# A change to a kernel

A Trainium2 kernel in Tile. Each change is traced through the code before it is run; then its result is given, and at the end why.

## The inputs

From the reference program:

~~~python
D_MODEL = 1024
BATCH = 1
SEQ = 256
DEPTH = 2
HEAD_DIM = 64
FOX_HEADS = 8
FOX_WIDTH = FOX_HEADS * HEAD_DIM
DIFF_HEADS = 4
DIFF_QK_WIDTH = DIFF_HEADS * 2 * HEAD_DIM
DIFF_V_DIM = 2 * HEAD_DIM
DIFF_V_WIDTH = DIFF_HEADS * DIFF_V_DIM
IN_SPLIT_SIZES = (FOX_WIDTH, FOX_WIDTH, FOX_WIDTH, FOX_HEADS, DIFF_QK_WIDTH, DIFF_QK_WIDTH, DIFF_V_WIDTH, D_MODEL, D_MODEL)
IN_SPLIT_POINTS = tuple(int(p) for p in np.cumsum(IN_SPLIT_SIZES)[:-1])
N_IN = int(sum(IN_SPLIT_SIZES))
FOX_V_OFFSET = 2 * FOX_WIDTH
DIFF_V_OFFSET = 3 * FOX_WIDTH + FOX_HEADS + 2 * DIFF_QK_WIDTH
BLOCK_Q = 128
REL_BUCKETS = 32
REL_MAX_DISTANCE = 128
FGATE_BIAS_INIT = 3.0
D_FF = 2816
N_EXPERTS = 8
TOP_K = 2
D_FF_EXPERT = 3584
LN_EPS = 1e-5
SUBLN_EPS = 1e-5
DEEPNORM_ALPHA = (2.0 * DEPTH) ** 0.25
DEEPNORM_BETA = (8.0 * DEPTH) ** -0.25
N_DENSE = (DEPTH + 1) // 2
N_MOE = DEPTH // 2
kernel_name = 'hybrid_fox_diffattn_deepnorm_moe'
~~~

The reference program's inputs, by name, type and shape:

~~~text
x: float32 [1, 256, 1024]
ln_in_g: float32 [1024]
ln_in_b: float32 [1024]
w_in: float32 [2, 1024, 5128]
b_fgate: float32 [2, 8]
lam_q1: float32 [2, 64]
lam_k1: float32 [2, 64]
lam_q2: float32 [2, 64]
lam_k2: float32 [2, 64]
subln_g: float32 [2, 128]
w_branch_fox: float32 [2, 512, 1024]
w_branch_diff: float32 [2, 512, 1024]
w_out: float32 [2, 1024, 1024]
ln_mix_g: float32 [2, 1024]
ln_mix_b: float32 [2, 1024]
rel_bias: float32 [32, 4]
w_ffn_gate_up: float32 [1, 1024, 5632]
w_ffn_down: float32 [1, 2816, 1024]
w_router: float32 [1, 1024, 8]
w_expert_gate_up: float32 [1, 8, 1024, 7168]
w_expert_down: float32 [1, 8, 3584, 1024]
ln_ffn_g: float32 [2, 1024]
ln_ffn_b: float32 [2, 1024]
~~~

## The kernel

This version passes the check below. Parts that the changes do not touch are left out, as marked.

~~~python
import math
from contextlib import ExitStack
import numpy as np
import concourse.bass as bass
from concourse import mybir
F32 = mybir.dt.float32
F32R = mybir.dt.float32r
BF = mybir.dt.bfloat16
I32 = mybir.dt.int32
AF = mybir.ActivationFunctionType
OP = mybir.AluOpType
AX = mybir.AxisListType.X
D = 1024
S = 256
DEPTH = 2
KT = D // 128
FOX = 512
D_FF = 2816
FK = D_FF // 128
NE = 8
FE = 3584
ALPHA = (2.0 * DEPTH) ** 0.25
EPS = 1e-5
BIG = -1e30
C_FQ, C_FK, C_FV, C_FG = 0, 512, 1024, 1536
C_DQ, C_DK, C_DV, C_GA, C_GB = 1544, 2056, 2568, 3080, 4104
PW = 2048
FIXED = 7
# ... lines 29 to 36 stand in the diff
    dist = 255 - j
    n = np.maximum(dist, 0)
    large = 16 + (np.log(np.maximum(n, 1) / 16.0) / math.log(8.0) * 16.0).astype(np.int64)
    bucket = np.where(n < 16, n, np.minimum(large, 31))
    band = np.zeros((36, 384), np.float32)
    band[bucket, j] = (dist >= 0).astype(np.float32)
    band[32:36] = np.where(dist >= 0, 0.0, BIG).astype(np.float32)
    rows = np.zeros((128, 30), np.float32)
    rows[0:8, 0] = 1.0
    rows[8:16, 1] = 1.0
    rows[16:32, 2] = -1.0
    rows[16:24, 3] = 1.0
    rows[24:32, 4] = 1.0
    rows[0:16, 5] = 1.0
    for r in range(32):
        rows[r, 6 + (r % 2) * 4 + (r % 8) // 2] = 1.0
    rows[:, 14:22] = [7, 6, 5, 4, 3, 2, 1, 0]
    rows[:, 14 + FIXED] = -16.0 * S
    rows[:, 22:30] = SLOTS
    return band, rows
class Slot:
    def __init__(self, raw, size, load):
        self.raw, self.size, self.part = raw, size, {"h": [], "l": []}
        self.load = load
# ... lines 61 to 64 left out
class Packed:
    half = [slice(0, 64), slice(64, 128)]
    def __init__(self, body, name, place, slots, room, gates, acc, banks, rides=False):
        self.b, self.nc, self.rides = body, body.nc, rides
        self.name, self.place, self.slots, self.room = name, place, slots, room
        self.gates, self.acc = gates, acc
        self.bank, self.out_bank = banks
        self.parts = 128 // slots
        self.gate, self.hid = {}, {}
    def times(self, outs, x, w, first, last):
        return [(out, x, w.at("r", a, n), first, last) for out, a, n in outs]
    def go(self, products, loads):
        if self.rides:
            self.b.beside.append((products, loads))
        else:
            self.b.together(products, loads)
# ... lines 81 to 84 left out
    def up(self, p, ks, ws):
# ... lines 86 to 89 left out
        products = []
        for k, w in zip(ks, ws):
            for bk, (base, n) in zip(self.up_banks, cuts):
                outs = [(bk[self.slots * q:self.slots * (q + 1), :n], base + q * n, n) for q in range(self.parts)]
                products += self.times(outs, self.b.got[self.name][0](k), w, k == 0, k == KT - 1)
        self.go(products, [w.load for w in ws])
# ... lines 96 to 98 left out
    def up_end(self, p, bks, cuts):
        pool, _, _, gtag, gbufs = self.room
        for i, (bk, (base, n)) in enumerate(zip(bks, cuts)):
            if p % 2 == 0:
                self.gate[i] = pool.tile([128, 512], F32, name="gsilu", tag=gtag, bufs=gbufs)[:, :n]
                self.nc.scalar.activation(self.gate[i], bk[:, :n], AF.Silu)
            else:
                r = self.b.row_tile("rows")[:, :n]
                self.nc.vector.tensor_mul(r, bk[:, :n], self.gate[i])
                row = 512 * (WIDE[p][0] - 7) + base
                self.turn(r, slice(0, 128), n, [(row + q * n, q) for q in range(self.parts)])
    def turn(self, r, rows, n, places):
        tag, bufs = self.room[1:3]
        s = n // 128
        def f():
            tb = self.b.tp_bank()
# ... lines 115 to 124 left out
    def up_pair(self, c, k0, w):
        if k0 == 0:
            self.up_bank = self.bank()
        products = []
        for k in range(2):
            outs = [(self.up_bank[self.half[h ^ (c >= 6)]], 1024 * k + 512 * h, 512) for h in range(2)]
            products += self.times(outs, self.b.got[self.name][0](k0 + k), w, k0 + k == 0, k0 + k == KT - 1)
        self.go(products, [w.load])
        if k0 + 2 == KT:
            x = self.up_bank
            self.b.settling.append(lambda: self.pair_end(c, x))
    def pair_end(self, c, b):
        nc, half, (pool, _, _, gtag, gbufs) = self.nc, self.half, self.room
        if c < 8:
            s = pool.tile([128, 512], F32, name="gsilu", tag=gtag, bufs=gbufs)
            if c < 6:
                self.gate[c] = self.gate[c + 1] = s
                nc.scalar.activation(s, b, AF.Silu)
            else:
                self.gate[6] = s
                nc.scalar.activation(s[half[0]], b[half[1]], AF.Silu)
        if c >= 6:
            chunks = [(0, 0)] if c == 6 else [(c - 7, 1), (c - 6, 0)]
            r = self.b.row_tile("rows")
            for i, h in chunks:
                nc.vector.tensor_mul(r[half[h]], b[half[h]], self.gate[i][half[h]])
            self.turn(r, half[0] if c == 6 else slice(0, 128), 512, [(512 * i, h) for i, h in chunks])
    def downs(self):
        if self.parts == 2:
            groups = [(512 * i, 4) for i in range(4)] + [(3072, 2), (3328, 2), (2048, 4), (2560, 4)]
            return [[(r, s, j), (r, s, j + 1)] for r, s in groups for j in range(0, s, 2)]
        out = [[(512 * i, 4, j), (512 * i, 4, j + 1)] for i in range(4) for j in (0, 2)]
        for r in (2048, 2816):
            out += [[(r, 3, 0), (r, 3, 1)], [(r, 3, 2), (r + 384, 3, 2)], [(r + 384, 3, 0), (r + 384, 3, 1)]]
        return out
    def down(self, keys, w, first, last):
        if first:
            self.dn = self.bank()
        products = []
        if self.parts == 2:
            for i, (r, _, j) in enumerate(keys):
                outs = [(self.dn[self.half[h]], 1024 * i + 512 * h, 512) for h in range(2)]
                products += self.times(outs, self.hid[r, j], w, first and i == 0, last and i == 1)
        else:
            for h in range(2):
                for i, (r, _, j) in enumerate(keys):
# ... lines 171 to 209 stand in the diff
        self.b.split(*y, self.dn)
        def f():
            back = [[self.b.got[self.name][1][half[h], t * 128:(t + 1) * 128] for t in range(2)] for h in range(2)]
            for t in range(2):
                bks = [self.out_bank() for _ in half]
                self.b.in_turn([(bk, back[h][t], y[i][half[h]], i == 0, i == 1) for i in range(2) for h, bk in enumerate(bks)])
                for h, bk in enumerate(bks):
                    cs = slice(h * 512, h * 512 + 512)
                    nc.vector.scalar_tensor_tensor(self.acc[t][:, cs], bk, self.gates[t][:, self.place:self.place + 1], self.acc[t][:, cs],
                                                   op0=OP.mult, op1=OP.add)
        self.b.later_on(f)
class Body:
    def __init__(self, ctx, tc, a):
        self.tc, self.nc, self.a = tc, tc.nc, a
        self.const = ctx.enter_context(tc.tile_pool(name="const", bufs=1))
        self.keep = ctx.enter_context(tc.tile_pool(name="keep", bufs=2))
        self.dram = ctx.enter_context(tc.tile_pool(name="scr", bufs=1, space=bass.MemoryType.DRAM))
    def bank(self, tag, bufs):
        return self.ps.tile([128, 512], F32, name=tag, tag=tag, bufs=bufs)
    def side(self, ctx, name):
        return ctx.enter_context(self.tc.tile_pool(name=name, bufs=1, side="right", reuse_waits="tile"))
# ... lines 231 to 233 left out
    def mm_bank(self):
        return self.bank("mm", self.nb["mm"])
    def tp_bank(self):
        return self.bank("tp", self.nb["tp"])
    def aux_bank(self):
        return self.bank("aux", self.nb["aux"])
    def o_bank(self):
        return self.bank("o", self.nb["o"])
    def mm(self, out, lhsT, rhs, start, stop):
        self.made = self.nc.tensor.matmul(out, lhsT, rhs, start=start, stop=stop)
    def keep_busy(self, n, bank, behind=None):
        with ExitStack() as ctx:
            if behind:
                ctx.enter_context(self.tc.issue_after(behind.ins))
            for _ in range(n):
                self.mm(bank, self.onesb, self.onesb[:, None, :].to_broadcast([128, 4, 128]), True, True)
    def gran(self, name, dt=F32):
        return self.gp.tile([128, 1024], dt, name=name, tag="g", bufs=self.ng)
    def hgran(self, name, dt=F32):
        return self.wk.tile([128, 1024], dt, name=name, tag="hT", bufs=2)
    def hrow(self, name, dt=F32):
        return self.keep.tile([128, D], dt, name=name, tag="h", bufs=4)
    def weights_in(self, ctx, name, slots, size, parts, part):
        def pool(x):
            return ctx.enter_context(self.tc.tile_pool(name=name + x, bufs=1, reuse_waits="tile"))
        self.raws, self.parts = (slots, size), (parts, parts, part)
        self.one_raw, self.loads = None, 0
# ... lines 261 to 265 left out
    def raw(self):
        n, size = self.raws
# ... lines 268 to 273 left out
    def load(self, src):
        A, B = src.shape[1], src.shape[2]
        n, size = A * B, min(A * B, self.raws[1])
# ... lines 277 to 285 left out
    def piece(self, src, behind=None):
        A, B = src.shape[1], src.shape[2]
        raws = self.load(src)
        each = A * B // 2
        out, made = [], []
        for i in range(A * B // each):
            made.append([x.tile([128, self.parts[2]], F32R, name=p, tag=p, bufs=n) for p, n, x in zip(("whi", "wlo"), self.parts, (self.hi, self.pp))])
# ... lines 293 to 307 left out
    def slot(self, src, split=False):
        m, n = src.shape[1:]
        raw = self.raw()
        self.loaded = self.nc.sync.dma_start(raw[:, :m * n].rearrange("p (a b) -> p a b", b=n), src)
        w = Slot(raw, m * n, self.loaded)
        if split:
            for a in range(0, w.size, 1024):
                n = min(1024, w.size - a)
                both = [pool.tile([128, 1024], F32R, name="w" + p, tag="w" + p, bufs=4) for p, pool in (("hi", self.pp), ("lo", self.wp))]
                for p, x in zip("hl", both):
                    w.part[p].append(x)
                self.parted = self.split(both[0][:, :n], both[1][:, :n], raw[:, a:a + n])
        return w
# ... lines 321 to 334 left out
    def feat_wide(self, out, xT, k0, w, c0):
        both = xT[2]
# ... lines 337 to 340 left out
    def summed(self, out, bank, scale=1.0):
        x = self.wk.tile([128, 512], F32, name="sums", tag="sums", bufs=2)
        self.nc.scalar.activation(x, bank, AF.Copy, scale=scale)
# ... lines 344 to 361 left out
    def stream(self, name):
        both = [self.wk.tile([128, 4, 2, 256], F32R, name=f"{name}{half}", tag="hT", bufs=2) for half in range(2)]
# ... lines 364 to 376 left out
    def put_T_first(self, parts, src, tt):
# ... lines 378 to 382 left out
        first = self.nc.scalar.activation(cut[0], b3, AF.Copy)
# ... lines 384 to 389 left out
        for _ in range(3):
# ... lines 391 to 408 left out
    def ln_tile(self):
        return self.keep.tile([128, 2, 6], F32, name="ln_st", bufs=4)
    def ln_stats(self, r, st, hf):
        self.nc.vector.bn_stats(out=st[:, hf], in_=r[:, hf * 512:(hf + 1) * 512])
# ... lines 413 to 419 left out
        for _ in range(3):
# ... lines 421 to 431 left out
    def ln_apply(self, r, scale, gb, then):
        nc = self.nc
        mv, rstd = scale
        for hf in range(2):
            cs = slice(hf * 512, hf * 512 + 512)
# ... lines 437 to 449 left out
        gb = self.spread()
        self.keep_busy(3, idle, self.made)
        def pattern(name, shape, dt, base_val, cmp, fill, base, step, mult, tag=None, home=None):
# ... lines 453 to 455 left out
                x = (home or c).tile(shape, dt, name=name, **({"bufs": 1} if home else {}))
# ... lines 457 to 460 left out
        self.ident = pattern("ident", [128, 128], F32, 0.0, OP.not_equal, 1.0, 0, -1, 1)
# ... lines 462 to 493 left out
        self.rows = c.tile([128, 30], F32, name="rows")
# ... lines 495 to 498 left out
        gb = []
# ... lines 500 to 512 left out
        far = self.wk.tile([128, 512], F32, name="far", tag="p", bufs=2)
# ... lines 514 to 523 left out
        hi = self.at.tile([128, 4, 256], F32R, name="bias_h", bufs=1)
        lo = self.at.tile([128, 4, 256], F32R, name="bias_l", bufs=1)
# ... lines 526 to 747 left out
        gate = {}
        for nm, c0 in (("a", C_GA), ("b", C_GB)):
# ... lines 750 to 761 left out
        beside(fox(), (z for part in (proj("dk", C_DK, 1.0), proj("dq", C_DQ, 0.125), values()) for z in part), 0)
        beside(diff(), (z for i in range(4) for z in gating(i)), 0)
# ... lines 764 to 794 left out
        both = self.wk.tile([128, 512], F32, name="wrb", tag="p", bufs=2)[:, :128].rearrange("p (k i e) -> p k i e", i=2, e=8)
# ... lines 796 to 807 left out
    def out_norm(self, h, xT, w, nk, g, b, routed=False):
        gb = self.gb_load(g, b, (self.wk, "gb", 4))
        first = nk % 4
# ... lines 811 to 813 left out
        st = [self.ln_tile() for _ in range(2)]
# ... lines 815 to 818 left out
        def go(i, hf, t, part=None):
            k0, n = cuts[i]
            a, z = (0, n) if part is None else (part * n // 2, (part + 1) * n // 2)
            if i + a == 0:
                ps[t, hf] = self.aux_bank() if hf else self.mm_bank()
            last = k0 + z == nk
            self.tok(ps[t, hf], xT, k0 + a, pcs[i, hf][a:z], t, 0, 512, i + a == 0, last)
            if last:
                cs = slice(hf * 512, hf * 512 + 512)
                with self.tc.high_priority():
                    self.nc.vector.scalar_tensor_tensor(r[t][:, cs], h[t][:, cs], ALPHA, ps[t, hf], op0=OP.mult, op1=OP.add)
                    self.ln_stats(r[t], st[t], hf)
# ... lines 831 to 889 left out
        with self.tc.high_priority():
            self.hold = norm(0, self.ln_scale(st[0]))
            scale = self.ln_scale(st[1])
        self.first, self.late = None, self.hold
        norm(1, scale)
        return r, out[1]
    def ffn(self, xT):
# ... lines 897 to 899 left out
        for i in range(11):
# ... lines 901 to 906 left out
            if i == 0:
                pcs = [self.piece(w[:, :, c0:c0 + 256], self.hold if c0 else None) for c0 in (0, D_FF)]
                for t in range(2):
# ... lines 910 to 912 left out
                    s = self.wk.tile([128, 512], F32, name="silu", tag="p", bufs=2)
                    nc.scalar.activation(s[:, :256], b[:, :256], AF.Silu)
                    nc.vector.tensor_mul(s[:, :256], s[:, :256], b[:, 256:])
                    tb = self.tp_bank()
# ... lines 917 to 921 left out
            s, u = (self.wk.tile([128, 512], F32, name=x, tag=y, bufs=2) for x, y in (("silu", "p"), ("up", "p2")))
# ... lines 923 to 931 left out
            cs = slice((i % 2) * 512, (i % 2) * 512 + 512)
# ... lines 933 to 939 left out
    def route(self, lg):
        nc = self.nc
        V = nc.vector
        def small(name, shape, dt=F32):
# ... lines 944 to 968 left out
        place = small("place", [128, 8])
        V.tensor_reduce(place, cmp, axis=AX, op=OP.add)
        at = small("at", [128, 8, 8])
# ... lines 972 to 979 left out
        eid = by_place("eid", self.iota[:, 0:8])
        eidi = small("eidi", [128, 8], I32)
# ... lines 982 to 990 left out
        both = small("pos_t", [128, 2, 8, 8])
# ... lines 992 to 994 left out
        V.tensor_reduce(pos, both, axis=AX, op=OP.add)
# ... lines 996 to 1010 left out
        gates = [by_place(f"gate{t}", comb[:, t]) for t in range(2)]
# ... lines 1012 to 1014 left out
        overi = small("overi", [128, 8], I32)
# ... lines 1016 to 1020 left out
        yield gates, overi, mxi
    def one_hots(self, hot, wants):
        for t in range(2):
            at = 0
            for _, place, first, w in wants:
                x = self.nc.vector.tensor_scalar(hot[:, t, at:at + w], self.iota[:, first:first + w], self.pos[t][:, place:place + 1],
# ... lines 1027 to 1029 left out
    def gather(self, h, wants, bank, hot=None):
        self.flush()
        nc = self.nc
        W = sum(x[3] for x in wants)
        whole = hot is not None
        if not whole:
            hot = self.row_tile("hot")[:, :2 * W].rearrange("p (t s) -> p t s", s=W)
            self.one_hots(hot, wants)
        xs, cols, at = [], [], 0
        for name, place, first, w in wants:
            cols.append(slice(at, at + w))
            at += w
            if w == 128:
                xs.append([self.hgran("x" + p, F32R).rearrange("p (k s) -> p k s", s=128) for p in "hl"])
            else:
                xs.append(self.wk.tile([128, 8, w], F32, name="xs", tag=f"xs{name}", bufs=1))
        each = min(512 // W, 4)
        groups = [[k0, min(each, KT - k0), None] for k0 in range(0, KT, each)]
        for go in [groups] if whole else [[x] for x in groups]:
            for t in range(2):
                for x in go:
                    k0, n, bk = x
                    if t == 0:
                        x[2] = bk = bank()
                    for i in range(n):
                        self.mm(bk[:, i * W:(i + 1) * W], h[t][:, (k0 + i) * 128:(k0 + i + 1) * 128], hot[:, t],
                                t + i == 0, t == 1 and i == n - 1)
            for k0, n, bk in go:
                self.gathered(xs, wants, cols, bk, k0, n, W)
        for x, (name, place, first, w), cs in zip(xs, wants, cols):
            tb = self.tp_bank()
            rows = [hot[:, t, cs] for t in range(2)]
            if w < 128:
                many = self.row_tile("many")
                for t in range(2):
                    rows[t] = many[:, t * 128:(t + 1) * 128]
                    nc.vector.tensor_copy(rows[t].rearrange("p (a s) -> p a s", s=w),
# ... lines 1067 to 1072 stand in the diff
            else:
                back = self.wk.tile([128, 256], F32R, name="back", tag=f"back{name}", bufs=1)
                get = lambda kt, x=x: x[:, kt]
            nc.scalar.activation(back, tb[:, :256], AF.Copy)
            self.got[name] = get, back
    def gathered(self, xs, wants, cols, bk, k0, n, W):
        b3 = bk[:, :n * W].rearrange("p (k s) -> p k s", s=W)
        for x, (_, _, _, w), cs in zip(xs, wants, cols):
            if isinstance(x, list):
                self.split(*(y[:, k0:k0 + n] for y in x), b3[:, :, cs])
            else:
                self.nc.scalar.activation(x[:, k0:k0 + n], b3[:, :, cs], AF.Copy)
    def tile_mm(self, outs, x, w, flats, first, last):
        for n, out in enumerate(outs):
            for i, act in enumerate(x):
                for j, part in ((0, "h"), (1, "h")):
                    self.mm(out, act[j], w.at(part, flats[i] + n * 512, 512), first and i + j == 0, False)
        for n, out in enumerate(outs):
            for i, act in enumerate(x):
                self.mm(out, act[0], w.at("l", flats[i] + n * 512, 512), False, last and i == len(x) - 1)
    def together(self, products=(), loads=()):
        products, loads = list(products), list(loads)
        for p, l in self.beside:
            products += p
            loads += l
        self.beside = []
        if products:
            self.in_turn(products, loads)
    def settle(self):
        old, self.settling = self.settling, []
        for f in old:
            f()
    def in_turn(self, products, after=()):
        made = []
        for x in products:
            self.mm(*x)
            made.append(self.made.ins)
        for x in after:
            self.behind(made[0], x.ins, mybir.DependencyClass.Sync)
        for x, y in zip(made, made[1:]):
            self.behind(y, x, mybir.DependencyClass.NoSync)
    def behind(self, ins, other, kind):
        self.tc.add_manual_dep(ins, other.name, mybir.DependencyInfo(kind, mybir.DependencyReason.DATA), reason="order")
    def row_tile(self, name, dt=F32):
        return self.pk.tile([128, 512], dt, name=name, tag="rows", bufs=self.nrows)
    def later_on(self, f):
        self.put_off.append(f)
    def flush(self):
        old, self.put_off = self.put_off, []
        for f in old:
            f()
# ... lines 1124 to 1130 left out
    def job(self, wg, wd, name, side, gates, place, acc, banks):
        nc = self.nc
        gate, hid, dn = {}, {}, {}
        bank, out_bank = banks
        def hidden(i, s, bk):
            nc.vector.tensor_mul(s, s, bk)
            def f():
                tb = self.tp_bank()
# ... lines 1139 to 1148 left out
        def settled(chunks, bks):
            for i, bk in zip(chunks, bks):
                if i < 7:
                    gate[i] = self.pp.tile([128, 512], F32, name="silu", tag="silu", bufs=4)
# ... lines 1153 to 1155 left out
        def pair(c):
            for k0 in range(0, KT, 2):
                w = self.slot(wg(k0, 2, 512 * c, 1024), True)
                if k0 == 0:
                    bks = [bank() for _ in range(2)]
# ... lines 1161 to 1166 left out
        def wide(c, m):
            for k in range(KT):
                w = self.slot(wg(k, 1, 512 * c, 512 * m), True)
                if k == 0:
                    bks = [bank() for _ in range(m)]
# ... lines 1172 to 1176 left out
        def down(i, j):
            first, last = i + j == 0, i == 6 and j == 2
            keys = [(512 * i, 4, j), (512 * i, 4, j + 1)]
            w = self.slot(wd(keys), True)
            if first:
                dn.update((hf, bank()) for hf in range(2))
            self.tile_mm([dn[hf] for hf in range(2)], [hid[i, j], hid[i, j + 1]], w, (0, 1024), first, last)
            if side:
                side.go(side.down(keys, w, first, last), [w.load])
                if last:
                    self.settling.append(side.end)
            self.step()
        def end():
            ys = []
            for hf in range(2):
                y = [self.pp.tile([128, 512], F32R, name="y", tag="silu", bufs=4) for _ in range(2)]
                self.split(*y, dn[hf])
                ys.append(y)
            def f():
                for hf, y in enumerate(ys):
                    cs = slice(hf * 512, hf * 512 + 512)
                    for t in range(2):
                        bk = out_bank()
                        for i, part in enumerate(y):
                            self.mm(bk, self.got[name][1][:, t * 128:(t + 1) * 128], part, i == 0, i == 1)
                        nc.vector.scalar_tensor_tensor(acc[t][:, cs], bk, gates[t][:, place:place + 1], acc[t][:, cs],
                                                       op0=OP.mult, op1=OP.add)
# ... lines 1204 to 1210 left out
                    yield from wide(c, m)
        def downs():
            for i in range(7):
                for j in (0, 2):
                    down(i, j)
                    if i == 6 and j == 2:
                        end()
                    yield 1
        return ups(), downs()
    wanted = [("7", 7, 0, 32), ("0", 0, 0, 128), ("far", 0, 128, 64)]
    def plain_job(self, wg, wd, tile, tail, ready=()):
        def ups():
            for p, (c, m) in enumerate(WIDE):
                for k in range(0, KT, 2):
                    ks = (k, k + 1)
                    tile.up(p, ks, [ready[p, i] if (p, i) in ready else self.slot(wg(i, 1, 512 * c, 512 * m)) for i in ks])
                    self.flush()
                    self.settle()
# ... lines 1229 to 1252 stand in the diff
        first, routing = routing
        nc, a, tc = self.nc, self.a, self.tc
        wg = a["w_expert_gate_up"][0]
        wd = a["w_expert_down"][0]
        def weights(e):
            sg = wg[bass.ds(e, 1)].rearrange("o (k p) n -> p (o k) n", p=128)
            sd = wd[bass.ds(e, 1)]
            def down(keys, c0=0, n=D):
                (r, s, j), (r1, _, j1) = keys[0], keys[-1]
                if r1 == r:
                    return sd[:, r:r + 128 * s].rearrange("o (p s) n -> p (o s) n", s=s)[:, j:j1 + 1, c0:c0 + n]
                return sd[:, r:r1 + 128 * s].rearrange("o (g p s) n -> p (o g) s n", p=128, s=s)[:, :, j, c0:c0 + n]
            return lambda k0, nk, c0, n: sg[:, k0:k0 + nk, c0:c0 + n], down
        self.banks(ctx, "experts_ps", mm=4, tp=2, aux=2)
        pool = self.pk = self.wk
        self.ahead(self.wp, "raw", RING, self.tiles[:2 * KT - AHEAD] + self.tiles[2 * KT:RING + AHEAD])
        eidi = next(routing)
        self.put_off, self.nrows = [], 5
# ... lines 1271 to 1287 stand in the diff
                    if place == 0:
                        side = Packed(self, "far", 0, 64, (self.pp, "far", 4, "gfar", 3), gates, acc, banks, rides=True)
                    up, down = self.job(*weights(eid[place]), name, side, gates, place, acc, banks)
                else:
                    tile = Packed(self, name, place, SLOTS[place], (pool, "near", 4, "gsilu", 3), gates, acc, banks)
                    up, down = self.plain_job(*weights(eid[place]), tile, place == places[-1], self.ready if place == 7 else ())
                yield from up
                for n, z in enumerate(down):
                    if n == 4 and k + 1 < len(places) and places[k + 1] in groups:
                        self.gather(h, groups[places[k + 1]], self.tp_bank)
                    yield z
        def merge(x, y, parts, lead):
            i = j = 0
            ends = [(sum(p[0] for p in parts[:n + 1]), sum(p[1] for p in parts[:n + 1])) for n in range(len(parts))]
            at = (0, 0)
            for n, (ex, ey) in enumerate(ends):
                ly = ey - (lead if n == len(ends) - 1 else 0)
                while i < ex or j < ey:
                    if i < ex and (i - at[0]) * (ly - at[1]) <= (j - at[1]) * (ex - at[0]):
                        i += 1
                        yield next(x)
                    else:
                        j += 1
                        yield next(y)
                at = ex, ey
        big = chain((0, 1, 2), (self.mm_bank, self.tp_bank))
        small = chain((7, 6, 5, 4, 3), (self.aux_bank, self.tp_bank))
        self.gather(h, self.wanted[:1], self.mm_bank, first[:, :, :32])
        def both_chains():
            for i in range(KT):
                if i == 4:
                    self.gather(h, self.wanted[1:], self.mm_bank, first[:, :, 32:])
                yield next(small)
            self.front.close()
            self.pp = self.side(self.later, "parts")
            yield from merge(big, small, MERGE, 8)
        for n, z in enumerate(both_chains()):
# ... lines 1325 to 1344 stand in the diff
                self.later_on(spreads.pop(0))
            if n == 14:
                with tc.issue_after(self.parted[0].ins):
                    for t in range(2):
                        acc.append(self.hrow(f"acc{t}"))
                        nc.scalar.activation(acc[t], h[t], AF.Copy, scale=ALPHA)
        cells = [(t, hf, slice(hf * 512, hf * 512 + 512)) for t in range(2) for hf in range(2)]
        with tc.manual_schedule(engines={mybir.EngineType.DVE}):
            mvs = []
            for st in self.last_st:
                mv = self.keep.tile([128, 2], F32, name="ln_mv")
                nc.vector.bn_aggr(out=mv, in_=st)
                mvs.append(mv)
            ves = [self.keep.tile([128, 1], F32, name="ln_ve") for _ in mvs]
            for mv, ve in zip(mvs, ves):
                nc.vector.tensor_scalar(ve, mv[:, 1:2], EPS, None, op0=OP.add)
            todo = list(cells)
# ... lines 1362 to 1368 stand in the diff
    def spread_rows(self, g, b):
        nc = self.nc
        one = self.wk.tile([1, 128], F32, name="one_row", bufs=1)
        nc.gpsimd.memset(one, 1.0)
        oner = self.wk.tile([1, 128], F32R, name="one_row_r", bufs=1)
        nc.vector.tensor_copy(oner, one)
        gb = [[self.pp.tile([128, 512], F32, name="ln_gb", tag="far", bufs=4) for _ in range(2)] for _ in range(2)]
        spreads = []
        for row, xs in zip((g, b), gb):
            for hf, x in enumerate(xs):
                nc.sync.dma_start(x[0:1], row[None, hf * 512:(hf + 1) * 512])
                def f(x=x):
                    parts = [self.row_tile("parts", F32R)[0:1] for _ in range(2)]
                    self.split(*parts, x[0:1])
                    def spread():
                        bk = self.tp_bank()
                        self.in_turn([(bk, oner, p, i == 0, i == 1) for i, p in enumerate(parts)])
                        nc.scalar.activation(x, bk, AF.Copy)
                    self.later_on(spread)
                spreads.append(f)
        return gb, spreads
    def overflow(self, h, gates, overi, most, weights, eid, acc):
        nc, tc = self.nc, self.tc
        with tc.If(most > 0):
            for place, base in enumerate(SLOTS):
                more = nc.values_load(overi[0:1, place:place + 1], min_val=-S, max_val=S)
                for n in range(2 if place == 7 else 1):
                    with tc.If(more > 128 * n):
                        self.rest(h, self.pos, gates, weights(eid[place]), place, base + 128 * n, acc)
    def rest(self, h, pos, gates, w, place, base, acc):
        nc = self.nc
        wg, wd = w
        col = self.wk.tile([128, 2], F32, name="o_col", bufs=1)
        hot = []
        hb = self.tp_bank()
        for t in range(2):
            nc.vector.tensor_scalar(col[:, t:t + 1], pos[t][:, place:place + 1], -float(base), None, op0=OP.add)
            x = self.pp.tile([128, 512], F32, name="o_hot", tag="silu", bufs=4)
            nc.vector.tensor_scalar(x[:, :128], self.iota[:, :128], col[:, t:t + 1], None, op0=OP.is_equal)
            nc.tensor.transpose(hb[:, t * 128:(t + 1) * 128], x[:, :128], self.ident)
# ... lines 1409 to 1415 stand in the diff
                kt = 4 * q + i
                for t in range(2):
                    self.mm(bk[:, i * 128:(i + 1) * 128], h[t][:, kt * 128:(kt + 1) * 128], hot[t][:, :128],
                            t == 0, t == 1)
            nc.scalar.activation(xT[:, q * 512:(q + 1) * 512], bk, AF.Copy)
        hT = []
        for c in range(7):
            bks = []
            for c0 in (512 * c, FE + 512 * c):
                bk = self.mm_bank()
                for kt in range(KT):
                    raw = self.pp.tile([128, 512], F32, name="o_raw", tag="gfar", bufs=3)
                    nc.sync.dma_start(raw, wg(kt, 1, c0, 512).rearrange("p k n -> p (k n)"))
                    self.mm(bk, xT[:, kt * 128:(kt + 1) * 128], raw, kt == 0, kt == KT - 1)
                bks.append(bk)
            s = self.pp.tile([128, 512], F32, name="silu", tag="silu", bufs=4)
            nc.scalar.activation(s, bks[0], AF.Silu)
            nc.vector.tensor_mul(s, s, bks[1])
            tb = self.tp_bank()
            s3 = s.rearrange("q (p s) -> q s p", s=4)
            for i in range(4):
                nc.tensor.transpose(tb[:, i * 128:(i + 1) * 128], s3[:, i], self.ident)
            x = self.pp.tile([128, 512], F32, name="o_h", tag="eh", bufs=self.neh)
            nc.scalar.activation(x, tb, AF.Copy)
            hT.append(x)
        for hf in range(2):
            dn = self.tp_bank()
            for i in range(28):
                raw = self.pp.tile([128, 512], F32, name="o_raw", tag="gfar", bufs=3)
                nc.sync.dma_start(raw, wd([(512 * (i // 4), 4, i % 4)], 512 * hf, 512).rearrange("p k n -> p (k n)"))
                self.mm(dn, hT[i // 4][:, i % 4 * 128:(i % 4 + 1) * 128], raw, i == 0, i == 27)
            cs = slice(hf * 512, hf * 512 + 512)
            y = self.row_tile("o_y")
            nc.scalar.activation(y, dn, AF.Copy)
            for t in range(2):
                bk = self.mm_bank()
                self.mm(bk, back[:, t * 128:(t + 1) * 128], y, True, True)
                nc.vector.scalar_tensor_tensor(acc[t][:, cs], bk, gates[t][:, place:place + 1], acc[t][:, cs],
                                               op0=OP.mult, op1=OP.add)
    def run(self):
        with ExitStack() as early, ExitStack() as later, ExitStack() as front:
            with ExitStack() as ctx:
                self.ng = 11
                self.weights_in(ctx, "dense_w", 5, PW, 6, PW // 2)
                self.wk = ctx.enter_context(self.tc.tile_pool(name="dense", bufs=2))
# ... lines 1461 to 1465 left out
            with ExitStack() as ctx:
                self.neh = 7
                self.weights_in(ctx, "experts_w", RING, PW, 0, 0)
                self.wk = ctx.enter_context(self.tc.tile_pool(name="experts", bufs=2, reuse_waits="tile"))
                self.moe(ctx, h, routing, self.a["ln_ffn_g"][1], self.a["ln_ffn_b"][1])
    def dense(self):
# ... lines 1472 to 1477 left out
        xs = []
# ... lines 1479 to 1482 left out
        gb = self.setup()
        tt, hT = self.stream("hT")
        st = [self.ln_tile() for _ in range(2)]
        with self.tc.manual_schedule(engines={mybir.EngineType.DVE}):
            for hf in range(2):
                self.ln_stats(xs[0], st[0], hf)
            for t in range(2):
                scale = self.ln_scale(st[t])
                splits = []
                self.ln_apply(xs[t], scale, gb, lambda hf: splits.append(self.put_T_first([tt[p, hf] for p in "hl"], xs[t][:, hf * 512:(hf + 1) * 512], t)))
                first = [self.applied, self.gb_last]
                for hf in range(2):
                    last = splits[hf]()
# ... lines 1496 to 1500 left out
        self.late = last
        for l in range(DEPTH):
# ... lines 1503 to 1508 left out
            if l == 0:
                fT = self.ffn(hT)
                wd = a["w_ffn_down"][0].rearrange("(k p) n -> p k n", p=128)
# ... lines 1512 to 1517 left out
def kernel(**inputs):
# ... lines 1519 to 1523 left out
    band, rows = constants()
# ... lines 1525 to 1533 left out
~~~

## The check

Each version is built for the chip and then run in the instruction-level simulator with its race detector on. The run must end, and the outputs must be finite and agree with the reference within bounds. A version can fail by a data race, a semaphore race, a deadlock, NaN or inf, wrong values, a read of memory that it has not written, or a refusal by the build. The simulator fills memory that was never written with NaN and refuses most reads of bytes that still belong to an earlier tile. Tile gives a tile its slot at its first write; tiles of one tag take their slots in the order in which the code first writes them, while other ready work may be reordered; a deadlock over slots is found when the kernel is built.

## Change 1, to the kernel above

~~~diff
--- before.py
+++ after.py
@@ -29,8 +29,8 @@
 SLOTS = [192, 128, 128, 64, 64, 32, 32, 32]
 UPS = (0, 6, 2, 8, 4, 10, 12)
 RING, AHEAD = 8, 9
-BRANCH, LEAD = 2, 6
-MERGE = ((42, 47), (50, 14), (42, 46))
+MERGE = ((42, 47), (50, 14), (42, 45))
+BRANCH, LAST = 96, "3"
 WIDE = ((0, 4), (7, 4), (4, 3), (11, 3))
 def constants():
     j = np.arange(384)
@@ -171,39 +171,47 @@
                     q = 2 * h + i
                     products += self.times([(self.dn[32 * q:32 * q + 32], 1024 * i + 512 * h, 512)], self.hid[r, j], w, first, last)
         return products
-    def last_y(self, bank):
-        y = self.b.pp.tile([128, 512], F32, name="y", tag="gfar", bufs=3)
-        self.nc.scalar.activation(y, bank, AF.Copy)
+    def gated(self, src):
+        y = self.b.pp.tile([128, 512], F32, name="y", tag="gfar", bufs=3)[:, :src.shape[1]]
+        self.nc.scalar.activation(y, src, AF.Copy, scale=self.b.slot_gate)
         return y
+    def seed(self):
+        b = self.b
+        self.sums = [[b.mm_bank() for _ in range(2)] for _ in range(2)]
+        b.in_turn([(self.sums[t][h], b.ident, self.acc[t][:, h * 512:h * 512 + 512], True, False) for h in range(2) for t in range(2)])
     def last(self, keys, ws, st):
-        nc, b, half = self.nc, self.b, self.half
+        b, half = self.b, self.half
         back = b.got[self.name][1].bitcast(F32)
-        y = self.last_y(self.dn)
-        bks = [[b.mm_bank() for _ in range(2)] for _ in range(2)]
-        for t in range(2):
-            b.in_turn([(bks[h][t], back[half[h], t * 128:(t + 1) * 128], y[half[h]], True, False) for h in range(2)])
-        def products(x, ks, w, first, last):
+        y = self.gated(self.dn)
+        def products(outs, ks, w, first, last):
             out = []
             for i, (r, _, j) in enumerate(ks):
-                out += self.times([(x[half[i % 2]], 512 * i, 512)], self.hid[r, j], w, first and i < 2, last and i >= len(ks) - 2)
+                for x, c0, n, size in outs:
+                    out += self.times([(x[half[i % 2]], size * i + c0, n)], self.hid[r, j], w, first and i < 2, last and i >= len(ks) - 2)
             b.in_turn(out, [w.load])
-        def give(h, t, y):
-            cs = slice(h * 512, h * 512 + 512)
-            b.mm(bks[h][t], back[:, t * 128:(t + 1) * 128], y, False, True)
-            nc.vector.scalar_tensor_tensor(self.acc[t][:, cs], bks[h][t], self.gates[t][:, self.place:self.place + 1], self.acc[t][:, cs],
-                                           op0=OP.mult, op1=OP.add)
-            b.ln_stats(self.acc[t], st[t], h)
+        def give(h, c0, y, stop):
+            n = y.shape[1]
+            b.in_turn([(self.sums[t][h][:, c0:c0 + n], back[:, t * 128:(t + 1) * 128], y, False, stop) for t in range(2)])
+            for t in range(2):
+                for c in range(c0, c0 + n, 256):
+                    self.nc.vector.bn_stats(out=st[t][:, 2 * h + c // 256], in_=self.sums[t][h][:, c:c + 256])
         with b.tc.manual_schedule(engines={mybir.EngineType.PE}):
-            xs = [b.aux_bank() for _ in range(2)]
-            products(xs[0], keys, ws[0], True, True)
-            y0 = self.last_y(xs[0])
-            products(xs[1], keys[:2], ws[1], True, False)
-            give(0, 0, y0)
-            products(xs[1], keys[2:], ws[2], False, True)
-            y1 = self.last_y(xs[1])
-            give(0, 1, y0)
+            x = b.aux_bank()
+            products([(x, 0, 512, 512)], keys[:4], ws[0], True, False)
             for t in range(2):
-                give(1, t, y1)
+                b.in_turn([(self.sums[t][h], back[half[h], t * 128:(t + 1) * 128], y[half[h]], False, False) for h in range(2)])
+            products([(x, 0, 512, 512)], keys[4:], ws[1], False, True)
+            ya = self.gated(x)
+            x = b.tp_bank()
+            two = [x[:, c:c + 256] for c in (0, 256)]
+            products([(two[0], 0, 256, 512), (two[1], 256, 256, 512)], keys[:4], ws[2], True, False)
+            give(0, 0, ya, True)
+            products([(two[0], 0, 256, 256)], keys[4:], ws[3], False, True)
+            yb = self.gated(two[0])
+            products([(two[1], 0, 256, 256)], keys[4:], ws[4], False, True)
+            give(1, 0, yb, True)
+            give(1, 256, self.gated(two[1]), True)
+        return self.sums
     def end(self):
         nc, half = self.nc, self.half
         y = [self.b.row_tile("y", F32R) for _ in range(2)]
@@ -1067,6 +1075,11 @@
                                           hot[:, t, None, cs].to_broadcast([128, 128 // w, w]))
             for t in range(2):
                 nc.tensor.transpose(tb[:, t * 128:(t + 1) * 128], rows[t], self.ident)
+            if name == LAST:
+                for t in range(2):
+                    self.mm(tb[:, 256:257], rows[t], self.gates[t][:, place:place + 1], t == 0, t == 1)
+                self.slot_gate = self.wk.tile([128, 1], F32, name="slot_gate", bufs=1)
+                nc.vector.tensor_copy(self.slot_gate, tb[:, 256:257])
             if w == 128:
                 back = self.wk.tile([128, 256], F32R, name="back", tag="backb", bufs=2)
                 get = [lambda kt, g=g: g[:, kt] for g in x]
@@ -1229,24 +1242,27 @@
                     yield 1
         def downs():
             loads = tile.downs()
-            ends = 11 if tail else 13
-            keys = loads[12] + loads[13]
-            ready = {}
+            ends = 9 if tail else 13
             for i in range(0, ends + 1, 2):
-                if tail and i == BRANCH:
-                    ready = {n: self.slot(wd(loads[n])) for n in range(i, i + LEAD)}
-                    self.branch()
-                ws = [ready[n] if n in ready else self.slot(wd(loads[n])) for n in (i, i + 1)]
-                tile.go([y for n, w in enumerate(ws) for y in tile.down(loads[i + n], w, i + n == 0, i + n == ends)],
-                        [w.load for w in ws])
+                ws = [self.slot(wd(loads[n])) for n in (i, i + 1)]
+                made = [tile.down(loads[i + n], w, i + n == 0, i + n == ends) for n, w in enumerate(ws)]
+                if tail and i >= 4:
+                    for y, w in zip(made, ws):
+                        tile.go(y, [w.load])
+                else:
+                    tile.go(made[0] + made[1], [w.load for w in ws])
                 if i == 12:
                     self.settling.append(tile.end)
                 self.flush()
                 self.settle()
+                if tail and i == 4:
+                    tile.seed()
                 yield 1
             if tail:
-                late = [self.slot(wd(keys, 0, 512))] + [self.slot(wd(loads[n], 512, 512)) for n in (12, 13)]
-                tile.last(keys, late, self.last_st)
+                first, last = (loads[n] + loads[n + 1] for n in (10, 12))
+                late = [self.slot(wd(keys, c0, n)) for keys, c0, n in
+                        ((first, 0, 512), (last, 0, 512), (first, 512, 512), (last, 512, 256), (last, 768, 256))]
+                self.sums = tile.last(first + last, late, self.last_st)
                 yield 1
         return ups(), downs()
     def moe(self, ctx, h, routing, g, b):
@@ -1271,17 +1287,19 @@
         acc = []
         gates = []
         eid = {}
-        self.got, self.beside, self.settling = {}, [], []
+        self.got, self.beside, self.settling, self.gates = {}, [], [], gates
         groups = {6: [("6", 6, 0, 32), ("5", 5, 0, 32), ("4", 4, 0, 64), ("3", 3, 0, 64)]}
         for place in (1, 2):
             groups[place] = [(str(place), place, 0, 128)]
+        def expert(place):
+            if place == 7:
+                eid[place] = FIXED
+            elif place not in eid:
+                with tc.issue_after(self.loaded.ins):
+                    eid[place] = nc.sync.value_load(eidi[0:1, place:place + 1], min_val=0, max_val=NE - 1)
         def chain(places, banks):
             for k, place in enumerate(places):
-                if place == 7:
-                    eid[place] = FIXED
-                else:
-                    with tc.issue_after(self.loaded.ins):
-                        eid[place] = nc.sync.value_load(eidi[0:1, place:place + 1], min_val=0, max_val=NE - 1)
+                expert(place)
                 name = str(place)
                 if place < 3:
                     side = None
@@ -1325,20 +1343,21 @@
             if n == 6:
                 both, overi, mxi = next(routing)
                 gates += both
-            if n == 70:
+            if n == 60:
+                for place in range(NE):
+                    expert(place)
                 early, (most,) = nc.values_load_multi_w_load_instructions(mxi[0:1, 0:1], min_val=-S, max_val=S)
                 order = ctx.enter_context(ExitStack())
                 for x in early:
                     if x.ins.engine in (mybir.EngineType.DVE, mybir.EngineType.Activation):
                         order.enter_context(tc.issue_after(x.ins))
-                def branch():
-                    while self.put_off:
-                        self.flush()
-                    self.overflow(h, gates, overi, most, weights, eid, acc)
-                self.branch = branch
-                self.last_st = [self.ln_tile() for _ in range(2)]
-            if n == 72:
+                self.last_st = [self.keep.tile([128, 4, 6], F32, name="last_st", bufs=2) for _ in range(2)]
+            if n == 62:
                 order.close()
+            if n == BRANCH:
+                while self.put_off:
+                    self.flush()
+                self.overflow(h, gates, overi, most, weights, eid, acc)
             if n == 160:
                 gb, spreads = self.spread_rows(g, b)
             if n > 160 and n % 4 == 0 and spreads:
@@ -1362,7 +1381,7 @@
             for n, rs in enumerate(zip(*[self.rsqrt_steps(ve) for ve in ves])):
                 if n > 0 and todo:
                     t, hf, cs = todo.pop(0)
-                    nc.vector.scalar_tensor_tensor(acc[t][:, cs], acc[t][:, cs], mvs[t][:, 0:1], gb[0][hf], op0=OP.subtract, op1=OP.mult)
+                    nc.vector.scalar_tensor_tensor(acc[t][:, cs], self.sums[t][hf], mvs[t][:, 0:1], gb[0][hf], op0=OP.subtract, op1=OP.mult)
             for t, hf, cs in cells:
                 nc.vector.scalar_tensor_tensor(acc[t][:, cs], acc[t][:, cs], rs[t], gb[1][hf], op0=OP.mult, op1=OP.add)
                 nc.sync.dma_start(a["out"][t * 128:(t + 1) * 128, cs], acc[t][:, cs])
@@ -1409,7 +1428,7 @@
             hot.append(x)
         back = self.wk.tile([128, 256], F32, name="o_back", tag="backb", bufs=2)
         nc.vector.tensor_copy(back, hb[:, :256])
-        xT = self.hgran("o_xT")
+        xT = self.pp.tile([128, 1024], F32, name="o_xT", tag="whi", bufs=4)
         for q in range(2):
             bk = self.mm_bank()
             for i in range(4):
~~~

### Trace

**1. The diff, hunk by hunk.**
- Constants: `MERGE` last pair 46→45; `BRANCH = 96`; `LAST = "3"`; `LEAD` goes.
- `gated`, `seed`, `last`: acc is put into four mm banks by identity matmuls; expert 3's last products go to one aux bank and a tp bank cut into `two`; tag `gfar` (3); `st` becomes [128,4,6].
- `gather`: a gate per slot in `tb[:, 256:257]`, copied to `slot_gate` [128,1].
- `downs` of `plain_job`: five plain steps, then five late loads.
- `moe`: `expert()`, all ids at n == 60, overflow at n == 96.
- Final norm reads `self.sums`; `o_xT` moves to tag `whi` in `pp`.

**2. Step counts.** Do the generators still match `MERGE`? A small job has 4 entries of `WIDE` × 4 k pairs = 16 ups. Without tail, `ends = 13` gives i = 0,2,…,12, 7 yields, so 23. With tail, `ends = 9` gives 5 yields plus 1, so 22. Total 4×23+22 = 114; `both_chains` takes 8 first, leaving 106 = 47+14+45. The count agrees.

**3. State at n == 96.** Part one is 42+47 = 89 steps, n = 8..96. At i = 41 big is taken when 41·47 = 1927 ≤ 42j, so at j = 46 (1932). Big yields its last step and small yields n = 96. Is anything of job 0 pending? Small's step runs `tile.go` (which drains `beside`), `flush`, then `settle`, which calls `side.end`; then `while self.put_off: self.flush()` empties the rest. Small has made 55 = 23+23+9 steps: it is inside ups of place 5, with an aux bank open. The printed overflow code uses mm and tp banks only. Job 0's 28 ups and 14 downs are done, so mm banks are not held by an open group.

**4. Tiles of the overflow.** Place 1 was gathered during job 0's downs, so its two `hT` tiles are live, and `o_xT` uses `whi` instead: [128,1024] four-byte, bufs 4, the same as `slot`'s `whi` in `pp`. `o_back` shares `backb` (2) with place 1's back; place 0's back had its last read in the flushed `f`, so one slot is free. `gates` filled at n == 6, `acc` at n == 14, `eid` at n == 60 all precede 96. No gap shows here.

**5. slot_gate.** `rows[t]` is [128,128] F32 (`many`), the gate [128,1] F32, the output [128,1] in `tb`. Its first matmul has start at t == 0, which clears bits of the bank, not data, so the transposes in columns 0:256 stay readable. Place 3 is gathered in place 7's downs at about step 20, after gates exist. `many` repeats the 64 slots, so all 128 partitions of `slot_gate` are written.

**6. Seed.** Is acc complete at i == 4? The lead of 8 puts big's end before small's last 8 steps: two ups, five downs, one last. The flushes in the two ups and the first three downs add big's output, and place 4's `f` went earlier. `seed` takes all four mm banks; after it the printed tail asks for aux and tp only. Each bank gets one full-width start, so its bits are set over 512 columns and later products with start False add. `give` on 256 columns adds too.

**7. Late loads.** `downs` for parts 2: indices 0..7 the four 512 groups, 8 and 9 the two-wide groups, 10,11 at r = 2048, 12,13 at r = 2560. `first` and `last` have 4 keys each. Sizes 4×512 = 2048 = PW, and 4×256 = 1024. Five slots of a ring of 8. Flat offsets `size * i + c0` fit both.

**8. gfar order.** y, ya, yb and the last one are four tiles on three slots. The fourth waits for y's matmuls, which are issued well before it on PE. No cycle.

**9. First aux product.** `products([(x, 0, 512, 512)], keys[:4], ws[0], True, False)`: i = 0 starts half 0 (partitions 0–63), i = 1 starts half 1 (64–127), i = 2,3 add. The halves are separate quadrants, so the clears are disjoint. Then keys[4:] add. Correct.

**10. The split tp bank.** `two = [x[:, c:c + 256] for c in (0, 256)]` are columns 0:256 and 256:512 of one 2 KiB bank. The call is `products([(two[0], …), (two[1], …)], keys[:4], ws[2], True, False)`, start being `first and i < 2`. Does the second start hurt the first group? In list order, which `in_turn` keeps:
- i = 0: two[0] half 0 start True: writes P0, bits set on columns 0:256, quadrants 0,1.
- i = 0: two[1] half 0 start True.
- i = 1: two[0] then two[1], half 1, both start True.
- i = 2: two[0] half 0 start False.

The Trainium skill (PSUM page) says a `first_mm` matmul clears the bits of the whole 2 KiB bank on the quadrants written, and that a later matmul without it overwrites where the bit is clear. The second start at i = 0 therefore clears two[0]'s bits on quadrants 0,1. At i = 2, two[0] half 0 is overwritten with P2 and P0 is lost. At i = 3 the same happens in half 1: P1 is lost. two[1] set its own bits after the clear, so it keeps all its products.

**11. Can another line save it?** `mm` passes start straight through. The later `products([(two[0], …)], keys[4:], ws[3], False, True)` only adds. Nothing preloads two[0]. The existing `gather` uses `t + i == 0`, one start per bank; here there are two per half. So output columns 512:768 lack hidden chunks 0 and 1 of keys[:4], 2 of 28 chunks for expert place 3. The values stay finite: the overwritten words hold valid products. They go through `gated(two[0])` into sums[t][1], into `bn_stats`, and on to the output of every token in that slot group.

**12. Remaining places.** `scalar_tensor_tensor` takes one PSUM input (`self.sums[t][hf]`), legal on VectorE. `bn_stats` fills indices 2h + c//256 = 0..3, all four before `bn_aggr`. PE writes to two[1] beside the ScalarE read of two[0] share a bank, which Tile orders.

**13. Weighing.** The only fault found is the double start in the tp bank. It holds on every schedule, since the matmul order is pinned, and on a chip it raises no error. Two of 28 chunks missing in a quarter of the columns should exceed the bounds of a kernel that keeps split-precision products; the bounds themselves are not printed. Forecast: the build and run end, and the outputs are finite but wrong.

Verdict before the run: it gives wrong values (chance of passing: 6 in 100).

### Result

The version deadlocked.

~~~text
DeadlockException: Deadlock detected!
Tile o_back_8449 (needed by I-8423, BassTileConditionalBlock from kernel.py::1411) is waiting for a slot of tag 'backb' of pool 'experts' (bufs=2); only 1 of that tag's slots is held (by back_7973), but this control-flow block can't start until as many are free as its body uses.
If the tiles on a line above must be live at the same time, raise bufs= for their tag or give some of them another tag.
  line 1548, in kernel: with _tile.TileContext(nc, schedule_with_timeline_sim=True) as tc:
~~~

## Trying a fix

The message says that the conditional block cannot take tag `backb` (bufs=2): `back_7973` holds one slot, and the body, which calls `rest` and so makes `o_back` nine times, needs both. `BRANCH = 96` set it off. The big chain gathers place 1 at n == 4 of place 0's downs and reads that back only in place 1's `end`, after the block. Trace step 4 counted one free slot as enough. The repair tried here takes `o_back` off a tag held across the block. `rows` has five slots, all past their last printed use once `put_off` is empty, and adds no space; one `rest` needs three at most. The hidden fault of trace step 10 is mended too: the second start in the bank of `two` clears the bits of `two[0]`. One start per half, at `c0 == 0`, serves both column ranges, as in `gather`.

~~~diff
--- before.py
+++ after.py
@@ -188,5 +188,5 @@
             for i, (r, _, j) in enumerate(ks):
                 for x, c0, n, size in outs:
-                    out += self.times([(x[half[i % 2]], size * i + c0, n)], self.hid[r, j], w, first and i < 2, last and i >= len(ks) - 2)
+                    out += self.times([(x[half[i % 2]], size * i + c0, n)], self.hid[r, j], w, first and i < 2 and c0 == 0, last and i >= len(ks) - 2)
             b.in_turn(out, [w.load])
         def give(h, c0, y, stop):
@@ -1427,5 +1427,5 @@
             nc.tensor.transpose(hb[:, t * 128:(t + 1) * 128], x[:, :128], self.ident)
             hot.append(x)
-        back = self.wk.tile([128, 256], F32, name="o_back", tag="backb", bufs=2)
+        back = self.row_tile("o_back")[:, :256]
         nc.vector.tensor_copy(back, hb[:, :256])
         xT = self.pp.tile([128, 1024], F32, name="o_xT", tag="whi", bufs=4)
~~~

The block no longer asks for `backb`, so place 1's back may stay live across it. `o_back` and two `o_y` tiles fit in five `rows` slots. In `two`, the first start clears the bank for its half, and the second range overwrites on clear bits before it adds. The main risk is another tag that the block wants in full and that likely left-out code still holds, such as `eh`, `silu` or `whi`. A pass is more likely than not. Chance of passing: 66 in 100.

The patched version stopped with an error in the simulator.

~~~text
RuntimeError: I-17442: start=False matmul into tp_17421 outside an open accumulation group in that PSUM bank (none started, already stopped, or the data belongs to another group): missing start=True?
~~~

### A second try, on top of the first

The deadlock is gone, and the refusal that now shows lies in the lines of `two`, where the first try's patch fell short. From tile 17421, counting likely numbers: eight products, `give(0, 0, …)` with two matmuls and four `bn_stats`, four products that close `two[0]`, then a `y` tile and its copy. I-17442 is then the first product of `two[1]` with `keys[4:]`. Since `c0 == 0` left the bank one group, the stop on `two[0]` had closed it for `two[1]`. Two ranges finished apart need a bank each, with a start each; `tp` has two, and `mm` is full of sums. `give(1, 0, yb, True)` has the same slip: it stops `sums[t][1]` before `give(1, 256, …)` adds. Its stop must be the later one, and the `bn_stats` of that bank must follow it.

~~~diff
--- before.py
+++ after.py
@@ -188,5 +188,5 @@
             for i, (r, _, j) in enumerate(ks):
                 for x, c0, n, size in outs:
-                    out += self.times([(x[half[i % 2]], size * i + c0, n)], self.hid[r, j], w, first and i < 2 and c0 == 0, last and i >= len(ks) - 2)
+                    out += self.times([(x[half[i % 2]], size * i + c0, n)], self.hid[r, j], w, first and i < 2, last and i >= len(ks) - 2)
             b.in_turn(out, [w.load])
         def give(h, c0, y, stop):
@@ -194,5 +194,5 @@
             b.in_turn([(self.sums[t][h][:, c0:c0 + n], back[:, t * 128:(t + 1) * 128], y, False, stop) for t in range(2)])
             for t in range(2):
-                for c in range(c0, c0 + n, 256):
+                for c in range(0, 512 if stop else 0, 256):
                     self.nc.vector.bn_stats(out=st[t][:, 2 * h + c // 256], in_=self.sums[t][h][:, c:c + 256])
         with b.tc.manual_schedule(engines={mybir.EngineType.PE}):
@@ -203,6 +203,5 @@
             products([(x, 0, 512, 512)], keys[4:], ws[1], False, True)
             ya = self.gated(x)
-            x = b.tp_bank()
-            two = [x[:, c:c + 256] for c in (0, 256)]
+            two = [b.tp_bank()[:, :256] for _ in range(2)]
             products([(two[0], 0, 256, 512), (two[1], 256, 256, 512)], keys[:4], ws[2], True, False)
             give(0, 0, ya, True)
@@ -210,5 +209,5 @@
             yb = self.gated(two[0])
             products([(two[1], 0, 256, 256)], keys[4:], ws[4], False, True)
-            give(1, 0, yb, True)
+            give(1, 0, yb, False)
             give(1, 256, self.gated(two[1]), True)
         return self.sums
~~~

Each 256-column range now has its own bank, start and stop, so neither clears nor closes the other. Each bank of sums gets one start from `seed` and one stop, and all its `bn_stats` come after that stop and fill the four indices. The new risk is the second `tp` bank: a transpose or spread still holding it would delay `two[1]`, yet its reader waits for nothing in `last`. A hidden numerical fault is the remaining doubt. Chance of passing: 80 in 100.

The patched version passed the check.

The run confirms that both deadlock and group refusal are gone; it was not made on a chip. The patch cures the fault for the check and keeps the change. "Two ranges finished apart need a bank each" is too strong: `sums[t][1]` serves two ranges with one start and a late stop. The deferred stop and the separate banks were not run apart.

## Why change 1 failed

The message gives the rule for a tag such as `backb`, whose tiles the body makes itself: a control-flow block starts only when as many slots of that tag are free as its body uses. Before the change, `self.branch()` ran in place 3's downs at `i == 2`, after the last reads of the wide jobs' `back`. The second run gave another, as the simulator's message puts it: here a matmul with start False needs a group still open in its bank. Separate banks for `two` meet it and the PSUM page's clearing rule.

On a chip. The build stops while the instructions are being ordered, so no program exists and nothing reaches a chip.

The trace in hindsight. The forecast of a build that ends was wrong. Step 4 reached the right line, and its "place 0's back had its last read in the flushed `f`, so one slot is free" agrees with the message. Its conclusion "No gap shows here." is false: it took one free slot as enough and did not ask what the block needs before it starts. The diff moves `o_xT` away from `hgran`, whose tag `hT` has two slots that place 1's gather holds. `backb` had one of its two slots held by the same gather, and its line was left.

Steps 10 and 11 named a second fault, the two starts in one tp bank. The PSUM page supports that reading, but no run tested the two starts. The first try's single start met the refusal over a closed group instead, and the patched version gives each range its own bank. Step 6 passed `give` on 256 columns without asking which call stops the group; that stop was moved, and no run tested it where it first stood. The step counts in 2 and 3 hold on a recount.

To carry over. When a conditional block is placed or moved, count for each tag how many slots its whole body uses, and compare that with the slots not held by tiles that the body does not use and whose readers are written after the block. One free slot does not suffice for a body that uses two slots, both for tiles it makes itself. Where two column ranges share a PSUM bank, follow the starts and stops by bank and quadrant, not by column range.
